# A change to a kernel

A Trainium2 kernel in raw Bass. Each change is traced through the code before it is run; then its result is given, and at the end why.

## The inputs

From the reference program:

~~~python
D_MODEL = 1024
BATCH = 1
SEQ = 256
DEPTH = 1
N_META = 16
EPS = 1e-6
SB_HEADS = 8
SB_HEAD_DIM = D_MODEL // 16
SB_WIDTH = SB_HEADS * SB_HEAD_DIM
SB_BLOCK = 128
GLA_HEADS = 4
GLA_DV = D_MODEL // 8
GLA_DK = GLA_DV // 2
GLA_WIDTH = GLA_HEADS * GLA_DV
GLA_KW = GLA_HEADS * GLA_DK
GLA_GATE_RANK = 16
GLA_TAU = 16.0
GLA_CHUNK = 64
MIX_WIDTH = SB_WIDTH + GLA_WIDTH
IN_SPLITS = [SB_WIDTH, SB_WIDTH, SB_WIDTH, GLA_KW, GLA_KW, GLA_WIDTH, GLA_WIDTH, GLA_GATE_RANK]
IN_COLS = sum(IN_SPLITS)
PEER_HEADS = 8
PEER_NKEYS = 128
PEER_TOPK = 16
PEER_QDIM = 128
PEER_HALF = PEER_QDIM // 2
N_EXPERTS = PEER_NKEYS * PEER_NKEYS
PEER_BLOCK = 256
N_HEADS = 8
HEAD_DIM = 128
ATTN_WIDTH = N_HEADS * HEAD_DIM
N_IDX_HEADS = 8
IDX_DIM = 64
TOPK_MAX = 256
CONV_WIDTH = D_MODEL
CONV_K = 3
D_FF = ((8 * D_MODEL // 3 + 255) // 256) * 256
Q_BLOCK = 128
IDX_SCALE = (N_IDX_HEADS ** -0.5) * (IDX_DIM ** -0.5)
PROJ_WIDTH = int(sum(_PROJ_SIZES))
_drawn_inputs = setup_inputs
def setup_inputs(seed=0):
    out = dict(first_inputs(seed))
    for name, value in second_inputs(seed + 1).items():
        if name != "x":
            out[name + "_2"] = value
    return out
def setup_inputs(seed=0):
    import zlib
    import numpy as np
    out = dict(_drawn_inputs(seed))
    spreads = {}
    factors = {'norm_ffn_g_2': 4.068, 'norm_final_g_2': 2.824}
    for name, (base, spread) in spreads.items():
        noise = np.random.default_rng([zlib.crc32(name.encode()), seed]).standard_normal(out[name].shape)
        drawn = base * np.exp(spread * noise) if base else spread * noise
        out[name] = __import__('jax').numpy.asarray(drawn.astype(out[name].dtype))
    for name, factor in factors.items():
        out[name] = (out[name] * factor).astype(out[name].dtype)
    return out
~~~

## The kernel

This version passes the check below. Parts that the changes do not touch are left out, as marked.

~~~python
import math
from contextlib import ExitStack
import numpy as np
import concourse.bass as bass
from concourse import mybir
F32 = mybir.dt.float32
F32R = mybir.dt.float32r
BF16 = mybir.dt.bfloat16
U32 = mybir.dt.uint32
ALU = mybir.AluOpType
ACT = mybir.ActivationFunctionType
AX = mybir.AxisListType
P = 128
D = 1024
C = D // P
META = 16
REAL = 256
T = META + REAL
EPS = 1e-6
SB_HEADS, SB_DIM = 8, 64
GLA_HEADS, GLA_DK, GLA_DV = 4, 64, 128
# ... lines 22 to 29 left out
ROW = 2 * D
# ... lines 31 to 34 left out
IDX_HEADS, IDX_DIM = 8, 64
KEEP = min(256, T // 4)
IDX_SCALE = (IDX_HEADS ** -0.5) * (IDX_DIM ** -0.5)
CONV_K = 3
D_FF = ((8 * D // 3 + 255) // 256) * 256
# ... lines 40 to 42 left out
COLS = 128
# ... lines 44 to 54 left out
        at += n
    return first, dict(counts), at
FIRST, COUNT, BLOCKS = stages()
SMALL = {}
_at = 0
for _name, _n in (("glr", C * GLA_RANK), ("gate_up", GLA_HEADS * GLA_DK), ("norm1", C), ("norm2", C),
                  ("norm_ffn", C), ("sb_norm", 4),
                  ("gla_norm", 4), ("b_gate", 2), ("conv", CONV_K * C)):
    SMALL[_name] = (_at, _n)
# ... lines 64 to 70 stand in the diff
                  ("w_in_2_values_0", 8), ("w_in_2_features", 44), ("w_in_2_values", 4),
                  ("w_in_2_gates", 16), ("w_conv_out_2", 8), ("w_attn_out_2", 8), ("w_out_2", 8), ("w_gate_up_2", 2 * FF)):
    TILE0[_name] = _at
    _at += _n
BANKS = 4
WORK = 30020
TILES = _at
EARLY_AT, EARLY_STEP = SLOTS // 2 + 42, 10
BANK = [g % 2 if g < TILE0["w_out"] or 0 <= g - TILE0["w_peer_q"] < 8 else g % 2 + 2 if 0 <= g - TILE0["w_in_2_values_0"] < 8
# ... lines 80 to 84 left out
VALUE_AT = [512, 768, 0, 256]
SKIP_2 = [META] * 4 + [META - CONV_K + 1] * 16 + [META] * 8 + [0] * 8 + [META] * 8
PAIR = 2 * META
OWN_FROM = 6
OWN = (0, 5, 10, 15, 20, 26, 32)
def build(nc, stream, rows_dram, small_dram, keys_dram, kiwi_dram, gain_dram, x_dram, gain_rows_dram, meta_2_dram, out_dram):
    with ExitStack() as ctx:
        def sb(name, shape, dt=F32):
            return ctx.enter_context(nc.sbuf_tensor(name, shape, dt))
        def sem(name):
            return ctx.enter_context(nc.semaphore(name))
        ps = ctx.enter_context(nc.psum_tensor("ps", [P, 8, 512], F32))
        work = sb("work", [P, WORK])
        ring = sb("ring", [P, RING, BLOCK])
        res = sb("res", [P, C, T])
        w_hi = sb("w_hi", [P, RING, BLOCK], F32R)
        w_lo = sb("w_lo", [P, RING, BLOCK], F32R)
        x_hi = sb("x_hi", [P, C * T], F32R)
        x_lo = sb("x_lo", [P, C * T], F32R)
        x_peer = sb("x_peer", [P, C * REAL], F32R)
        peer_root = sb("peer_root", [P, 2])
        keys_sb = sb("keys_sb", [P, KEYS_COLS])
        small = sb("small", [P, SMALL_COLS])
        norm1_gain = sb("norm1_gain", [P, C])
        ones = sb("ones", [P, P])
        eps = sb("eps", [P, 1])
        zeros = sb("zeros", [P, P])
        ident = sb("ident", [P, P])
# ... lines 113 to 119 stand in the diff
        spare = sb("spare", [P, 2 * T])
        var, rstd = spare[:, 0:T], spare[:, T:2 * T]
        def tokens_of(x, n):
            return x[:, 0:C * n].rearrange("p (c t) -> p c t", c=C)
        x_parts = {n: (tokens_of(x_hi, n), tokens_of(x_lo, n)) for n in (T, REAL)}
        def view(name):
            at, n = SMALL[name]
            return small[:, at:at + n]
        glr_w = view("glr").rearrange("p (c n) -> p c n", c=C)
# ... lines 129 to 140 left out
        one = carve([("feat", 16 * T), ("ones_t", T), ("vtok", 3 * D), ("kbd", 4 * P), ("vbd", 512),
# ... lines 142 to 148 left out
        for name, n in (("gx", 2 * T), ("dq", 2 * REAL), ("eqm", 2 * REAL), ("eqw", 2 * P), ("km", 2 * PAIR), ("kx", 2 * P)):
# ... lines 150 to 175 left out
        sqh, rh = one["ke"], one["qall"][:, 0:2 * D].rearrange("p (k n) -> p k n", k=2)
# ... lines 177 to 185 left out
        for name, n in (("qp", PH * REAL), ("sc", CHAINS * 2 * NKEYS), ("v", 2 * TOPK), ("cand", SPREAD),
# ... lines 187 to 190 left out
                        ("diag", DIAGS * P), ("product", 2 * D), ("scaled", D), ("normed", D), ("stats", 24)):
# ... lines 192 to 196 left out
        sc = route["sc"].rearrange("p (c n) -> p c n", c=CHAINS)
        diag = route["diag"].rearrange("p (d n) -> p d n", d=DIAGS)
        expert = route["expert"].bitcast(U32)
        two = carve([("feat2", 60 * T), ("v2", D), ("kidup", T), ("wi", 16), ("score", 2 * T),
                     ("rel", 2 * T), ("selb", 2 * T), ("top8", 16), ("vis", 144), ("lm", 2 * T), ("pr", 2 * (META + T)),
                     ("stat", 4 * 16), ("pT", 2 * W), ("ya", C * REAL), ("yc", C * REAL),
                     ("yco", C * REAL)])
        kiwi_w = two["ya"][:, 0:KIWI_COLS].rearrange("p (c n) -> p c n", c=C)
        feat2 = two["feat2"].rearrange("p (n t) -> p n t", n=60)
# ... lines 206 to 211 stand in the diff
        pT = two["pT"].rearrange("p (t n) -> p t n", t=2)
        ya = two["ya"].rearrange("p (c t) -> p c t", c=C)
        yc = two["yc"].rearrange("p (c t) -> p c t", c=C)
        yco = two["yco"].rearrange("p (c t) -> p c t", c=C)
        QI, CU, CC, CB, KF, QF, GA, GB = 0, *range(4, 60, 8)
        ffa = carve([("ffa", FF * REAL), ("sg", 2 * REAL), ("up", 2 * REAL), ("out", 2 * D), ("gain", D), ("final_sq", 2 * D), ("final", 8)])
        hidden = ffa["ffa"].rearrange("p (n t) -> p n t", n=FF)
        sg = ffa["sg"].rearrange("p (n t) -> p n t", n=2)
# ... lines 220 to 225 left out
        landed = [sem(f"landed{i}") for i in range(RING)]
        block_begun, w_hi_ready, w_lo_ready = sem("block_begun"), sem("w_hi_ready"), sem("w_lo_ready")
        x_hi_ready, x_lo_ready = sem("x_hi_ready"), sem("x_lo_ready")
        keys_landed, kiwi_landed = sem("keys_landed"), sem("kiwi_landed")
        x_landed = [sem(f"x_landed{i}") for i in range(4)]
        small_landed, stored = sem("small_landed"), sem("stored")
        zeroed, consts = sem("zeroed"), sem("consts")
        vec_step, act_step, pool_step = sem("vec_step"), sem("act_step"), sem("pool_step")
        tile_ready = sem("tile_ready")
        tile_taken = [sem(f"tile_taken{i}") for i in range(BANKS)]
        squares_ready, folded, sum_ready, root_ready, normed = (
            sem(n) for n in ("squares_ready", "folded", "sum_ready", "root_ready", "normed"))
        glr_ready, glr_taken, gate_logits_ready, gate_biased, gate_soft = (
            sem(n) for n in ("glr_ready", "glr_taken", "gate_logits_ready", "gate_biased",
                             "gate_soft"))
        kbd_ready, z0_ready, z_ready, z_taken, soft_ready, sp_ready, s_ready, d_ready, a_ready = (
            sem(n) for n in ("kbd_ready", "z0_ready", "z_ready", "z_taken", "soft_ready", "sp_ready",
                             "s_ready", "d_ready", "a_ready"))
        vbd_ready, sb_out_ready, sb_mixed, pe_used_sp, sp_hi_ready, sp_lo_ready, exact_ready = (
            sem(n) for n in ("vbd_ready", "sb_out_ready", "sb_mixed", "pe_used_sp", "sp_hi_ready", "sp_lo_ready", "exact_ready"))
        z0_taken, q_zeroed = sem("z0_taken"), sem("q_zeroed")
        k_wide, wide_ready, wide_taken, mix_hi, mix_lo = (
            sem(n) for n in ("k_wide", "wide_ready", "wide_taken", "mix_hi", "mix_lo"))
        head_sq, head_sum, head_logged, head_rooted = (
            sem(n) for n in ("head_sq", "head_sum", "head_logged", "head_rooted"))
        q_exp_in, q_exp, q_decayed, k_exp, k_decayed, k_used = (
            sem(n) for n in ("q_exp_in", "q_exp", "q_decayed", "k_exp", "k_decayed", "k_used"))
        gla_masked, gla_out_ready, silu_ready, gla_mixed = (
            sem(n) for n in ("gla_masked", "gla_out_ready", "silu_ready", "gla_mixed"))
        residual, meta_values_ready = sem("residual"), sem("meta_values_ready")
        key_scores_ready, key_scores_taken, tops_shifted, tops_exp, experts_chosen, gates_ready = (
            sem(n) for n in ("key_scores_ready", "key_scores_taken", "tops_shifted", "tops_exp",
                             "experts_chosen", "gates_ready"))
        row_landed = [sem(f"row_landed{i}") for i in range(ROWS)]
        row_used, dotted, diag_ready, x_turned = (
            sem(n) for n in ("row_used", "dotted", "diag_ready", "x_turned"))
        gains_landed = sem("gains_landed")
        tok_scaled, tok_rooted, tok_kept, tok_normed, tok_turned, kept_turned, tok_squared, raw_squared = (
            sem(n) for n in ("tok_scaled", "tok_rooted", "tok_kept", "tok_normed", "tok_turned", "kept_turned", "tok_squared", "raw_squared"))
        early_hi, early_lo, xn_copied = sem("early_hi"), sem("early_lo"), sem("xn_copied")
        peer_hi, peer_lo, gained = sem("peer_hi"), sem("peer_lo"), sem("gained")
        peer_squared, peer_folded, peer_summed, peer_logged, peer_rooted, mix_lo_read = (
            sem(n) for n in ("peer_squared", "peer_folded", "peer_summed", "peer_logged", "peer_rooted", "mix_lo_read"))
        norm1_landed = sem("norm1_landed")
        meta_hi, meta_lo, glr_gained = sem("meta_hi"), sem("meta_lo"), sem("glr_gained")
        kiwi_ready, kiwi_taken, idx_ready, idx_taken = (
            sem(n) for n in ("kiwi_ready", "kiwi_taken", "idx_ready", "idx_taken"))
        logits_ready, masked_ready, probs_ready, probs_scaled, probs_turned, turned_taken = (
            sem(n) for n in ("logits_ready", "masked_ready", "probs_ready", "probs_scaled",
                             "probs_turned", "turned_taken"))
# ... lines 276 to 282 stand in the diff
            sem(n) for n in ("gain_landed", "down_ready", "final_step", "final_rooted", "out_ready"))
        X_MIX = 1
        X_CONV, X_ATTN = X_MIX + 1, X_MIX + 2
        HIDDEN0 = 2 * (X_ATTN + 1)
        AT_MIXED, AT_FFN = C, 2 * C
        def split_hi(act, b, turn=None):
            if b >= BLOCKS:
                return
            t, k = (0, b % RING) if turn is None else (turn, b % RING)
# ... lines 292 to 294 left out
            nc.scalar.activation(w_hi[:, k, :], ring[:, k, :], ACT.Copy).then_inc(w_hi_ready, 1)
# ... lines 296 to 302 left out
        def operand_hi(act, n, src, ready, value, each=1, halves=(0, 1), parts=None):
            parts = parts or x_parts[src.shape[2]]
            for half in halves:
# ... lines 306 to 308 left out
                nc.scalar.activation(parts[0][:, c, :], src[:, c, :], ACT.Copy).then_inc(x_hi_ready, 1)
# ... lines 310 to 369 left out
        def _(pool):
            g = nc.gpsimd
            for tile, value in ((ones[:, :], 1.0), (eps[:, :], EPS), (one["ones_t"], 1.0), (zeros[:, :], 0.0), (ident[:, :], 0.0),
# ... lines 373 to 379 left out
            g.affine_select(out=ident[:, :], in_=ident[:, :], compare_op=ALU.not_equal, fill=1.0, base=0,
# ... lines 381 to 383 left out
            v = one["rep"][0:PAIR, :].rearrange("p (h m) -> p h m", m=META)
# ... lines 385 to 394 left out
                                    pattern=[[1, n]], channel_multiplier=-1).then_inc(consts, 1)
            for n, (name, groups, size, inner) in enumerate((("bdtri", 8, META, META), ("blk64", 2, 64, 64),
                                                             ("bdm", 8, META, 64))):
                v = one[name].rearrange("p (g n) -> p g n", g=groups)
                g.affine_select(out=v, in_=v, compare_op=ALU.is_ge, fill=0.0, base=size - 1,
                                pattern=[[size, groups], [0, inner]],
                                channel_multiplier=-1).then_inc(pool_step, 1)
                pool.wait_ge(pool_step, n + 2)
                g.affine_select(out=v, in_=v, compare_op=ALU.is_ge, fill=0.0, base=0,
# ... lines 404 to 409 stand in the diff
                elif n == 8 or n % TOPK == 0:
                    pool.wait_ge(experts_chosen, n // TOPK + 2)
                if n >= ROWS:
                    pool.wait_ge(row_used, n - ROWS + 1)
                g.indirect_dma_start(
                    out=gathered[:, n % ROWS, :], out_offset=None, in_=rows_dram,
                    in_offset=bass.IndirectOffsetOnAxis(ap=expert[:, n:n + 1], axis=0)
                ).then_inc(row_landed[n % ROWS], 16)
            pool.wait_ge(dotted, SLOTS)
            g.memset(two["vis"], 0.0).then_inc(pool_step, 1)
# ... lines 420 to 425 stand in the diff
                g.tensor_tensor(yco[:, n, :], yco[:, n, :], feat2[:, GB + n, META:],
                                ALU.mult).then_inc(conv_gated, 1)
        QUERY_AT = {5: 6, 6: 14, 7: 22}
        AHEAD_AT = {8: 48, 9: 52}
        CONSTS = 12
        GLR_AFTER = 4
        @block.tensor
        def _(pe):
            mm = nc.tensor.matmul
# ... lines 435 to 476 left out
            def value_tile(b, g, j, first=0):
# ... lines 478 to 483 left out
                for c in range(C):
                    hi = w_hi[:, k:k + 2, c * P:(c + 1) * P]
                    lo = w_lo[:, k:k + 2, c * P:(c + 1) * P]
                    if j == 0:
                        i = mm(out[0:PAIR], x_meta[:, c, :, :], hi, start=c == 0, stop=False)
# ... lines 489 to 492 left out
                    if j == 0:
                        i = last = mm(out[0:PAIR], x_meta[:, c, :, :], lo, start=False, stop=c == C - 1)
# ... lines 495 to 527 left out
            def wide_scores():
                pe.wait_ge(q_decayed, 6)
                pe.wait_ge(k_wide, 3)
                for j in range(2):
                    mm(ps[:, 4, REAL * j:REAL * j + REAL], kx[:, j, :], qw[:, j, :, :, :], start=True, stop=True)
                    last = mm(ps[0:PAIR, 6 + j, :], km[:, j, :, :], qm[:, j, :, :, :], start=True, stop=True)
# ... lines 534 to 563 left out
            def suffix_sums(h):
# ... lines 565 to 579 left out
                mm(ps[:, 7, P:2 * P], ones[:, 0:P], sp_[:, h % 2, 2 * P:W], start=False, stop=True,
                   skip_group_check=True).then_inc(s_ready, 1)
# ... lines 582 to 587 left out
            def meta_values(half):
# ... lines 589 to 593 left out
                cols = slice(256 * half, 256 * half + 256)
                mm(ps[:, 5, cols], one["rep"][0:PAIR, :], vtok[0:PAIR, 0, cols], start=True,
                   stop=True).then_inc(meta_values_ready, 1)
            def gla_values():
                tiles_are_taken(pe, TILE0["w_in_values"] + 6)
                pe.wait_ge(gla_masked, 4)
                for h in range(GLA_HEADS):
                    o = ps[:, 2 + h // 2, 256 * (h % 2):256 * (h % 2) + 256]
                    cols = slice(512 + GLA_DV * h, 512 + GLA_DV * h + GLA_DV)
                    mm(o, vtok[:, 1, cols], A[:, h, 0:2 * P], start=True, stop=False)
                    mm(o[:, P:2 * P], vtok[:, 2, cols], A[:, h, 2 * P:W], start=False, stop=False)
                    last = mm(o, vtok[0:PAIR, 0, cols], A0[0:PAIR, h, :], start=False, stop=True)
# ... lines 606 to 612 left out
            def sb_values(half):
# ... lines 614 to 619 left out
                for h in range(4 * half, 4 * half + 4):
                    o = ps[64 * (h % 2):64 * (h % 2) + 64, 4 + h // 4, 256 * (h // 2 % 2):256 * (h // 2 % 2) + 256]
                    cols = slice(64 * h, 64 * h + 64)
                    i = mm(o, vtok[:, 1, cols], zm[:, h, 0:2 * P], start=True, stop=False)
                    if h in (4, 5):
                        i.then_inc(block_begun, 1)
                    mm(o[:, P:2 * P], vtok[:, 2, cols], zm[:, h, 2 * P:W], start=False, stop=False)
                    last = mm(o, one["vbd"][:, cols], zm[:, 8, 0:2 * P], start=False, stop=True)
# ... lines 628 to 691 left out
            def turn_tokens(t, bank):
                for c in range(C):
                    last = nc.tensor.transpose(ps[:, bank + c // 4, P * (c % 4):P * (c % 4) + P],
                                               xn2[:, c, P * t:P * t + P], ident[:, :])
# ... lines 696 to 728 left out
            def sum_squares():
                pe.wait_ge(peer_folded, 1)
                for t in range(2):
                    last = mm(ps[:, 7, t:t + 1], var[:, P * t:P * t + P], ones[:, 0:1], start=t == 0, stop=True,
                              skip_group_check=True)
# ... lines 734 to 738 left out
            def open_rows(t):
                for c in range(C):
                    mm(ps[:, Y_BANK[t] + c // 4, P * (c % 4):P * (c % 4) + P],
                       res[:, c, META + P * t:META + P * t + P], ident[:, :], start=c % 4 == 0, stop=False,
                       skip_group_check=True)
            def add_row(n):
                t, k = n // (SLOTS // 2), n % (SLOTS // 2)
                pe.wait_ge(diag_ready, n + 1)
                for j in range(2):
                    last = mm(ps[:, Y_BANK[t] + j, :], diag[:, n % DIAGS, :],
                              gathered[:, n % ROWS, D + 512 * j:D + 512 * j + 512],
                              start=False, stop=k == SLOTS // 2 - 1, skip_group_check=True)
                last.then_inc(row_used, 1)
            def turn_normed(half, at):
                pe.wait_ge(tok_normed, at)
                for c in range(4 * half, 4 * half + 4):
                    last = nc.tensor.transpose(ps[:, 6 + half, P * (c % 4):P * (c % 4) + P],
                                               route["normed"][:, P * c:P * c + P], ident[:, :])
                last.then_inc(tok_turned, 1)
            def turn_meta():
# ... lines 759 to 761 left out
                for c in range(C):
                    last = nc.tensor.transpose(ps[:, 6, META * c:META * c + META],
                                               route["normed"][0:META, P * c:P * c + P], ident[0:META, 0:META])
                last.then_inc(tok_turned, 1)
            def turn_kept(t):
                pe.wait_ge(tok_kept, t + 1)
                for c in range(C):
                    last = nc.tensor.transpose(ps[:, KEPT_BANK[t] + c // 4, P * (c % 4):P * (c % 4) + P],
                                               route["scaled"][:, P * c:P * c + P], ident[:, :])
# ... lines 771 to 812 left out
                if 0 <= m < 6 * EARLY_STEP and m % EARLY_STEP == 0:
                    t = m // EARLY_STEP
                    value_tile(FIRST["w_in_2_values_0"] + t // 2 * 2, TILE0["w_in_2_values_0"] + t, t % 2,
                               0 if t % 2 else 2 if t else 1)
            for t in (6, 7):
                value_tile(FIRST["w_in_2_values_0"] + 6, TILE0["w_in_2_values_0"] + t, t % 2, 0 if t % 2 else 2)
            def open_sums(chunks):
                for c in chunks:
                    tile_is_taken(pe, TILE0["w_out_2"] + c)
# ... lines 822 to 828 stand in the diff
                k = b % RING
                hi, lo = (x_hi[:, at:at + P] for at in (2 * k * REAL + P * t, (2 * k + 1) * REAL + P * t))
                first = None
                for x, w in ((hi, w_hi), (hi, w_lo), (lo, w_hi)):
                    for j in halves:
                        last = mm(ps[:, 4 + 2 * t + j, :], x, w[:, k, 512 * j:512 * j + 512],
                                  start=False, stop=True, skip_group_check=True)
                        first = last if first is None else first
                return first, last
            pe.wait_ge(early_hi, 3)
            pe.wait_ge(early_lo, 3)
            for half in range(2):
                turn_normed(half, 4 + half)
            b0, g0 = FIRST["w_in_2_features"], TILE0["w_in_2_features"]
            for n in range(4):
                column_block(b0 + n, g0 + n, T, operand=X_MIX if n == 0 else None, skip=SKIP_2[n], owed=n == 0)
                if n == 0:
                    turn_kept(1)
            xn = tokens_of(sq_late, T)
            pe.wait_ge(kiwi_landed, 16)
# ... lines 849 to 859 stand in the diff
                if n % 2 == 0:
# ... lines 861 to 867 stand in the diff
                rows = slice(64 * (h % 2), 64 * (h % 2) + 64)
                mm(ps[:, 4 + n % 2, 0:seen], feat2[rows, QI + h // 2, META + P * t:META + P * t + P],
                   two["kidup"][rows, 0:seen], start=True, stop=True).then_inc(idx_ready, 1)
            for n in range(3, 11, 2):
                with pe.Fori(n, n + 2) as i:
                    for k in range(RING):
                        column_block(b0 + k, g0 + k, T, i, i, skip=SKIP_2[n * RING])
            value_blocks("w_in_2_values", (2,))
            def attention_scores(n):
# ... lines 877 to 882 left out
            def attention_turn(n):
# ... lines 884 to 889 left out
                last = nc.tensor.transpose(turned[0:PAIR, 0:P], p[:, 0:PAIR], ident[:, :])
                for c in range(t + 1):
                    last = nc.tensor.transpose(turned[:, P * (c + 1):P * (c + 2)],
                                               p[:, PAIR + P * c:PAIR + P * (c + 1)], ident[:, :])
                last.then_inc(probs_turned, 1)
            def attention_values(n):
                t, h = n // 8, n % 8
                pe.wait_ge(turned_taken, n + 1)
                if n >= 8 and n % 4 == 0:
# ... lines 899 to 911 stand in the diff
                    column_block(b0 + n, g0 + n, T, owed=n == 0, skip=META)
                else:
                    column_block(FIRST["w_conv_out_2"] + n - 16, TILE0["w_conv_out_2"] + n - 16, REAL,
                                 operand=X_CONV if n == 16 else None)
                if n == 0:
                    tiles_are_taken(pe, g0)
                if n >= 2:
                    attention_values(n - 2)
                if 1 <= n < 17:
# ... lines 921 to 952 left out
        def _(act):
# ... lines 954 to 962 left out
            def root(k):
# ... lines 964 to 967 left out
                link(a(rstd[:, 0:n], ps[:, norm_bank(k), 0:n], ACT.Ln, scale=1.0 / D, bias=eps[:, 0:1]))
                a(rstd[:, 0:n], rstd[:, 0:n], ACT.Exp, scale=-0.5).then_inc(root_ready, 1)
            def take(g, out, tokens, turn=0, rows=P):
                act.wait_ge(tile_ready, turn + g + 1)
                a(out, bank_of(g)[0:rows, 0:tokens], ACT.Copy).then_inc(tile_taken[BANK[g]], 1)
# ... lines 973 to 989 left out
            def gate_softness():
                act.wait_ge(gate_biased, 2)
                link(a(gl, gx, ACT.Abs))
                link(a(gl, gl, ACT.Exp, scale=-1.0))
                a(gl, gl, ACT.Ln, bias=1.0).then_inc(gate_soft, 1)
            def decays():
# ... lines 996 to 1002 left out
                for j in range(2):
                    a(km[:, j, 0, :], bcum[:, j, 0:META], ACT.Exp, scale=-1.0, bias=bcum[:, j, META - 1:META])
                for j in range(2):
                    i = a(kx[:, j, :], bcum[:, j, META:META + P], ACT.Exp, scale=-1.0,
                          bias=bcum[:, j, META + P - 1:META + P])
                i.then_inc(q_exp, 1)
            def own_decay(n):
# ... lines 1010 to 1014 left out
                a(ke[:, n % KEY_BUFS, :], bcum[:, j, at:at + P], ACT.Exp, scale=-1.0,
                  bias=bcum[:, j, mid:mid + 1]).then_inc(k_exp, 1)
            def take_wide():
                act.wait_ge(wide_ready, 1)
                for j in range(2):
                    a(A[:, 2 * j:2 * j + 2, P:2 * P].rearrange("p e (i s) -> p e i s", s=SUB),
                      ps[:, 4, REAL * j:REAL * j + REAL].rearrange("p (i e s) -> p e i s", e=2, s=SUB),
                      ACT.Copy).then_inc(wide_taken, 1)
                    a(A0[0:PAIR, 2 * j:2 * j + 2, :].rearrange("p e (i s) -> p e i s", s=SUB),
                      ps[0:PAIR, 6 + j, :].rearrange("p (i e s) -> p e i s", e=2, s=SUB),
                      ACT.Copy).then_inc(wide_taken, 1)
            a(x_meta[:, :, 0, :], tokens_of(sq1, T)[:, :, 0:META], ACT.Copy).then_inc(meta_hi, 1)
# ... lines 1027 to 1039 left out
            def softness(n, cols):
# ... lines 1041 to 1046 left out
                s = soft[:, n % 2, 0:cols]
                link(a(s, zm[:, n, 0:cols], ACT.Abs))
                link(a(s, s, ACT.Exp, scale=-1.0))
                a(s, s, ACT.Ln, bias=1.0).then_inc(soft_ready, 1)
            def sums_hi(n):
# ... lines 1052 to 1054 left out
                a(sp_hi[:, n % 2, :], sp_[:, n % 2, :], ACT.Copy).then_inc(sp_hi_ready, 1)
            def weights(n, cols):
                act.wait_ge(d_ready, n + 1)
                a(zm[:, n, 0:cols], zm[:, n, 0:cols], ACT.Exp).then_inc(a_ready, 1)
# ... lines 1059 to 1061 left out
            def head_root(k, part, src, width):
                act.wait_ge(head_sum, k + 1)
                a(part, src, ACT.Ln, scale=1.0 / width, bias=eps[:, 0:1]).then_inc(head_logged, 1)
                act.wait_ge(head_logged, k + 1)
                a(part, part, ACT.Exp, scale=-0.5).then_inc(head_rooted, 1)
            def two_banks(x):
                return x.rearrange("p (b n) -> p b n", b=2)
            def mixed_hi(c, ready, at):
                act.wait_ge(ready, at)
                a(x_parts[REAL][0][:, c, :], mix[:, c, :], ACT.Copy).then_inc(mix_hi, 1)
            for s in range(16):
# ... lines 1073 to 1076 left out
                else:
# ... lines 1078 to 1081 left out
                    if n % 2 == 0:
                        cols = VALUE_AT[n // 3]
                        rows = P if n % 3 else PAIR
                        take(TILE0["w_in_values"] + n, vtok[0:rows, n % 3, cols:cols + 2 * COLS], 2 * COLS, rows=rows)
# ... lines 1086 to 1100 left out
            def query_hi(n):
                tile_is_taken(act, TILE0["w_out"] + n)
                a(peer_x[0][:, n, :], res[:, n, META:], ACT.Copy,
                  scale=small[:, gain2 + n:gain2 + n + 1]).then_inc(peer_hi, 1)
# ... lines 1105 to 1137 left out
            def take_scores(h):
                act.wait_ge(key_scores_ready, h + 1)
                a(sc[:, h:h + 9:8, :].rearrange("p t (x k) -> p t x k", x=2),
                  ps[:, 4:6, REAL * (h % 2):REAL * (h % 2) + REAL].rearrange("p x (t k) -> p t x k", t=2),
                  ACT.Copy).then_inc(key_scores_taken, 1)
            def take_query(h):
                take(TILE0["w_peer_q"] + h, qp[:, h, :], REAL)
            def gain_tokens(begin, end):
                for c in range(begin, end):
                    a(tokens_of(sq1, REAL)[:, c, :], res[:, c, META:], ACT.Copy,
                      scale=small[:, gain2 + c:gain2 + c + 1]).then_inc(gained, 1)
            def top_exp(c):
# ... lines 1150 to 1153 left out
                a(g, g, ACT.Exp, scale=peer_root[:, t:t + 1],
# ... lines 1155 to 1165 left out
            a(peer_root[:, :], ps[:, 7, 0:2], ACT.Ln, scale=1.0 / D, bias=eps[:, 0:1]).then_inc(peer_logged, 1)
            act.wait_ge(peer_logged, 1)
            a(peer_root[:, :], peer_root[:, :], ACT.Exp, scale=-0.5).then_inc(peer_rooted, 1)
# ... lines 1169 to 1173 left out
            def coefficient(n):
                act.wait_ge(dotted, n + 1)
                t = n // (SLOTS // 2)
                link(a(route["gelu"][:, n:n + 1], route["dot"][:, n:n + 1], ACT.Gelu, scale=peer_root[:, t:t + 1]))
                if n % TOPK == 0:
                    act.wait_ge(gates_ready, n // TOPK + 1)
                link(a(route["coef"][:, n:n + 1], route["gelu"][:, n:n + 1], ACT.Copy,
                       scale=route["gate"][:, n:n + 1]))
                if n >= DIAGS:
                    act.wait_ge(row_used, n - DIAGS + 1)
                a(diag[:, n % DIAGS, :], ident[:, :], ACT.Copy,
                  scale=route["coef"][:, n:n + 1]).then_inc(diag_ready, 1)
            stats = route["stats"].rearrange("p (t k) -> p t k", t=3)
            def token_squares(t):
                if t:
                    act.wait_ge(row_used, SLOTS)
                    a(gathered[:, 0, 0:512], ps[:, 5, :], ACT.Square, scale=D ** -0.5,
# ... lines 1191 to 1194 left out
                    link(a(gathered[:, 0, 512:D], ps[:, 4, :], ACT.Square, scale=D ** -0.5,
# ... lines 1196 to 1198 left out
                squared = route["sc"][:, 2 * NKEYS:2 * NKEYS + D]
                link(a(squared.rearrange("p (b n) -> p b n", b=2), ps[:, (2, 4)[t]:(2, 4)[t] + 2, :],
                       ACT.Square, scale=D ** -0.5, accum_out=stats[:, t, 0:1]))
            def first_root(t):
                link(a(stats[:, t, 2:3], stats[:, t, 0:1], ACT.Ln, bias=stats[:, 2, 3:4] if t else eps[:, 0:1]))
                link(a(stats[:, t, 3:4], stats[:, t, 2:3], ACT.Exp, scale=-1.0))
                link(a(stats[:, t, 4:5], stats[:, t, 2:3], ACT.Copy, scale=-0.5))
            def second_root(t):
                act.wait_ge(tok_squared, t + 1)
                link(a(stats[:, t, 5:6], stats[:, t, 1:2], ACT.Ln, scale=stats[:, t, 3:4], bias=eps[:, 0:1]))
                a(stats[:, t, 6:7], stats[:, t, 5:6], ACT.Exp, scale=-0.5,
                  bias=stats[:, t, 4:5]).then_inc(tok_rooted, 1)
                a(stats[:, t, 7:8], stats[:, t, 2:3], ACT.Exp, scale=-0.5).then_inc(tok_rooted, 1)
            def meta_root():
                act.wait_ge(gains_landed, 32)
                link(a(route["sc"][0:META, 2 * NKEYS + D:2 * NKEYS + 2 * D], meta_tok[:, :], ACT.Square, scale=D ** -0.5,
                       accum_out=stats[0:META, 2, 0:1]))
                link(a(stats[0:META, 2, 2:3], stats[0:META, 2, 0:1], ACT.Ln, bias=eps[0:META, 0:1]))
                a(stats[0:META, 2, 6:7], stats[0:META, 2, 2:3], ACT.Exp, scale=-0.5).then_inc(tok_rooted, 1)
# ... lines 1218 to 1223 left out
            def part_hi(at, half, tokens, signal):
                src, c = turned_part(half, tokens)
                act.wait_ge(tok_turned, at)
                a(x_parts[T][0][:, c, tokens], src, ACT.Copy).then_inc(signal, 1)
            def part_copy(half, tokens, signal, at):
                act.wait_ge(signal, at)
                src, c = turned_part(half, tokens)
                a(xn_late[:, c, tokens], src, ACT.Copy).then_inc(xn_copied, 1)
            def early_values(t):
                rows, cols = (P if t % 2 else PAIR), slice(2 * COLS * (t // 2), 2 * COLS * (t // 2) + 2 * COLS)
                take(TILE0["w_in_2_values_0"] + t, v2[t % 2][0:rows, cols], 2 * COLS, rows=rows)
            act.wait_ge(consts, CONSTS)
            for n in range(SLOTS):
# ... lines 1237 to 1266 left out
                elif n == SLOTS // 2 + 31:
                    part_copy(0, slice(0, META), early_lo, 3)
                    act.wait_ge(xn_copied, 3)
                    a(x_meta[:, :, 0, :], xn_late[:, :, 0:META], ACT.Copy).then_inc(meta_hi, 1)
# ... lines 1271 to 1281 left out
            act.dma_start(two["ya"][:, 0:KIWI_COLS], kiwi_dram).then_inc(kiwi_landed, 16)
# ... lines 1283 to 1289 left out
                part_copy(half, slice(META + P, T), x_lo_ready, 2 * X_MIX + half + 1)
            ahead(b0 + 1)
            for t in (6, 7):
                early_values(t)
            sq = tokens_of(sq_late, T)
            sq_r = tokens_of(sq_late, REAL)
            for n in range(4):
                if n > 1:
                    ahead(b0 + n)
# ... lines 1299 to 1310 stand in the diff
                        ahead(b0 + k, i)
                        skip = SKIP_2[n * RING]
                        take(g0 + k, feat2[:, i * RING + k, skip:], T - skip, i * RING)
            value_tiles("w_in_2_values", v2[2])
            stat = two["stat"]
            def probs(n):
                seen = META + P * (n // 8 + 1)
                act.wait_ge(masked_ready, n + 1)
                if n >= 2:
# ... lines 1320 to 1322 left out
            def turned(n):
# ... lines 1324 to 1327 left out
                link(a(pT[0:PAIR, n % 2, 0:P], ps[0:PAIR, 5, 0:P], ACT.Copy))
                end = P * (t + 2)
                a(pT[:, n % 2, P:end], ps[:, 5, P:end], ACT.Copy).then_inc(turned_taken, 1)
            def outputs(n):
                t, q = n // 2, n % 2
                act.wait_ge(attn_ready, 4 * (n + 1))
                a(ya[:, 4 * q:4 * q + 4, P * t:P * t + P],
                  ps[:, 6 + n % 2, :].rearrange("p (h m) -> p h m", h=4), ACT.Copy).then_inc(attn_taken, 1)
# ... lines 1336 to 1365 left out
            for n in range(8):
# ... lines 1367 to 1369 left out
                a(x_parts[REAL][0][:, n, :], ya[:, n, :], ACT.Copy).then_inc(peer_hi, 1)
            split_hi(act, b + 11)
            b, gain_at = FIRST["w_out_2"], SMALL["norm_ffn"][0]
            for n in range(8):
# ... lines 1374 to 1376 left out
                a(peer_x[0][:, n, :], res[:, n, META:], ACT.Copy,
                  scale=small[:, gain_at + n:gain_at + n + 1]).then_inc(peer_hi, 1)
# ... lines 1379 to 1396 left out
            def row_operand(src, b, turn=None):
                k = b % RING
                a(x_hi[:, 2 * k * REAL:(2 * k + 1) * REAL], src, ACT.Copy).then_inc(x_hi_ready, 1)
# ... lines 1400 to 1414 left out
            a(final_rstd[:, 0:1], final_sum[:, 0:1], ACT.Ln, scale=1.0 / D, bias=eps[:, 0:1]).then_inc(final_step, 1)
            act.wait_ge(final_step, 2)
            a(final_rstd[:, 0:1], final_rstd[:, 0:1], ACT.Exp, scale=-0.5).then_inc(final_rooted, 1)
# ... lines 1418 to 1420 left out
            a(half_mean, half_sum, ACT.Identity, scale=1.0 / D, bias=eps[:, 0:1]).then_inc(final_step, 1)
# ... lines 1422 to 1424 left out
            a(final_rstd[:, 1:2], final_sum[:, 1:2], ACT.Ln, scale=1.0 / D, bias=half_mean).then_inc(final_step, 1)
            act.wait_ge(final_step, 5)
            a(final_rstd[:, 1:2], final_rstd[:, 1:2], ACT.Exp, scale=-0.5).then_inc(final_rooted, 1)
            act.wait_ge(final_rooted, 2)
            act.wait_ge(half_gained, 1)
            a(out_tok[:, 1, 0:512], out_tok[:, 1, 0:512], ACT.Copy, scale=final_rstd[:, 1:2]).then_inc(half_ready, 1)
        @block.vector
        def _(dve):
# ... lines 1433 to 1498 left out
            def decayed_queries():
                dve.wait_ge(q_zeroed, 1)
# ... lines 1501 to 1528 left out
            def own_masks():
                dve.wait_ge(consts, CONSTS)
                dve.wait_ge(k_used, 2 * SUBS)
                for j in range(2):
                    for half in range(2):
                        cols = slice(2 * P * half, 2 * P * half + P)
                        tt(A[:, 2 * j:2 * j + 2, cols].rearrange("p e (i s) -> p e i s", s=SUB),
                           ps[:, 2 + j, REAL * half:REAL * half + REAL].rearrange("p (i e s) -> p e i s", e=2, s=SUB),
                           one["keep"][:, cols].rearrange("p (i s) -> p i s", s=SUB).unsqueeze(1).broadcast_to(
# ... lines 1538 to 1564 left out
            def softplus(n, cols):
# ... lines 1566 to 1568 left out
                stt(sp_[:, n % 2, 0:cols], zm[:, n, 0:cols], 0.0, soft[:, n % 2, 0:cols], ALU.max,
# ... lines 1570 to 1576 left out
            def log_weight(n, cols):
                dve.wait_ge(s_ready, n + 1)
                bank = 4 if n == 8 else 7
                tt(zm[:, n, 0:cols], zm[:, n, 0:cols], ps[:, bank, 0:cols], ALU.subtract).then_inc(d_ready, 1)
            def meta_value_blocks(half):
                cols = slice(256 * half, 256 * half + 256)
                dve.wait_ge(meta_values_ready, half + 1)
                tt(one["vbd"][:, cols], ps[:, 5, cols], one["bdm"][:, cols], ALU.mult).then_inc(vbd_ready, 1)
# ... lines 1585 to 1607 left out
            for s in range(16):
# ... lines 1609 to 1612 left out
                else:
# ... lines 1614 to 1617 left out
                    if n % 2:
                        cols = VALUE_AT[n // 3]
                        rows = P if n % 3 else PAIR
                        take(TILE0["w_in_values"] + n, vtok[0:rows, n % 3, cols:cols + 2 * COLS], 2 * COLS, rows=rows)
# ... lines 1622 to 1765 left out
            def dot(n):
# ... lines 1767 to 1773 left out
                v.tensor_tensor_reduce(
                    R["product"][:, D * (n % 2):D * (n % 2) + D], gathered[:, n % ROWS, 0:D],
# ... lines 1776 to 1798 left out
            def scale_sums(t):
                dve.wait_ge(row_used, SLOTS // 2 * (t + 1))
                dve.wait_ge(gains_landed, 32)
                if t:
                    for half in range(2):
                        if half:
                            dve.wait_ge(raw_squared, 1)
                        cols = slice(512 * half, 512 * half + 512)
                        tt(R["scaled"][:, cols], ps[:, 4 + half, :], gain_f[:, cols], ALU.mult).then_inc(tok_scaled, 1)
# ... lines 1808 to 1810 left out
            def square_scaled(t):
                dve.wait_ge(tok_scaled, 2 * t + 1)
                v.tensor_tensor_reduce(R["normed"], R["scaled"], R["scaled"], 1.0 / D, 0.0, ALU.mult, ALU.add,
                                       stats[:, t, 1:2]).then_inc(tok_squared, 1)
            def norm_tokens(t):
                dve.wait_ge(tok_rooted, (2, 4)[t])
                for half in range(2):
                    cols = slice(512 * half, 512 * half + 512)
                    stt(R["normed"][:, cols], R["scaled"][:, cols], stats[:, t, 6:7], gain_mix[:, cols], ALU.mult,
# ... lines 1820 to 1886 left out
            ahead(FIRST["w_in_2_values_0"] + 6)
            b0, g0 = FIRST["w_in_2_features"], TILE0["w_in_2_features"]
            for half in range(2):
                part_lo(half, slice(META + P, T), x_hi_ready, 2 * X_MIX + half + 1, x_lo_ready)
            ahead(FIRST["w_in_2_values_0"] + 7)
            ahead(b0)
            keep_tokens(1)
            ahead(b0 + 1)
            for half in range(2):
# ... lines 1896 to 1902 stand in the diff
                for h in range(IDX_HEADS):
                    n = 8 * t + h
                    if n % 2 == 0 and n:
                        ahead(b0 + 4 + n // 2)
                    dve.wait_ge(idx_ready, n + 1)
                    out = score[:, t, 0:seen] if h == 0 else rel[:, n % 2, 0:seen]
                    ts(out, ps[:, 4 + n % 2, 0:seen], 0.0, two["wi"][:, n:n + 1], ALU.max,
                       ALU.mult).then_inc(idx_taken, 1)
                    dve.wait_ge(idx_taken, n + 1)
# ... lines 1912 to 1914 left out
                link(tt(part, part, two["vis"], ALU.add))
            top8 = two["top8"]
            b = b0 + 12
            for t in range(2):
# ... lines 1919 to 1929 left out
                link(tt(part, part, two["vis"], ALU.add))
# ... lines 1931 to 1947 left out
            value_tiles("w_in_2_values", v2[2])
            stat = two["stat"]
# ... lines 1950 to 1959 left out
            def scale_probs(n):
# ... lines 1961 to 1963 left out
                link(ts(pr[:, n % 2, 0:META], pr[:, n % 2, META:PAIR], stat[:, 48 + n:49 + n], None, ALU.mult))
# ... lines 1965 to 2083 left out
def kernel(**inputs):
    import concourse.bacc as bacc
    from concourse.bass_utils import run_bass_kernel_spmd
    a = {k: np.asarray(v) for k, v in inputs.items()}
    w1, w2 = a["w_in"][0], a["w_in_2"][0]
    o1 = np.cumsum([0, 512, 512, 512, 256, 256, 512, 512, 16])
    o2 = np.cumsum([0, 1024, 1024, 1024, 512, 64, 8, 1024, 1024, 1024, 1024, 1024])
    def cut(w, o, *ids):
        return np.concatenate([w[:, o[i]:o[i + 1]] for i in ids], axis=1)
    gate = a["w_gate_2"][0].reshape(D, FF // 2, 1, 2 * COLS)
    up = a["w_up_2"][0].reshape(D, FF // 2, 1, 2 * COLS)
    gate_up = np.concatenate([gate, up], axis=2).reshape(D, 2 * D_FF)
    stream = np.concatenate([
# ... lines 2097 to 2109 left out
    ], axis=0)
    assert stream.shape == (BLOCKS, P, BLOCK)
    def features(w):
        return w.reshape(C, P, -1).transpose(1, 0, 2).reshape(P, -1)
    ki, wi = cut(w2, o2, 4), cut(w2, o2, 5)
    keys = np.concatenate([a["sub_keys1"][0].transpose(2, 0, 1), a["sub_keys2"][0].transpose(2, 0, 1)])
    parts = {
        "glr": features(cut(w1, o1, 7)),
        "gate_up": np.concatenate([a["w_gate_up"][0]] * (P // GLA_RANK)),
        "norm1": features(a["norm1_g"][0]), "norm2": features(a["norm2_g"][0]),
        "norm_ffn": features(a["norm_ffn_g_2"][0]),
        "sb_norm": a["sb_norm_g"][0].reshape(4, P).T, "gla_norm": a["gla_norm_g"][0].reshape(4, P).T,
        "b_gate": a["b_gate_up"][0].reshape(2, P).T,
        "conv": a["conv_w_2"][0].reshape(CONV_K * C, P).T,
    }
    small = np.concatenate([parts[k].reshape(P, n) for k, (_, n) in SMALL.items()], axis=1)
# ... lines 2126 to 2132 stand in the diff
              "meta_2": a["meta_tokens_2"],
              "tokens": np.ascontiguousarray(features(tokens.T))}
    nc = bacc.Bacc("TRN2", target_bir_lowering=False, num_devices=1,
                   dynamic_dma_scratch_size=2048)
    dram = {k: nc.dram_tensor(f"in_{k}", v.shape, F32, kind="ExternalInput").ap() for k, v in arrays.items()}
    out = nc.dram_tensor("out_dram", (P, C * REAL), F32, kind="ExternalOutput").ap()
    build(nc, dram["stream"], dram["rows"], dram["small"], dram["keys"], dram["kiwi"], dram["gain"], dram["tokens"], dram["gain_rows"], dram["meta_2"], out)
    r = run_bass_kernel_spmd(nc, [{f"in_{k}": v for k, v in arrays.items()}], core_ids=[0])
    got = r.results[0]["out_dram"]
    return np.ascontiguousarray(got.reshape(P, 2, D).transpose(1, 0, 2)).reshape(1, REAL, D)
~~~

## The check

Each version is built for the chip and then run in the instruction-level simulator with its race detector on. The run must end, and the outputs must be finite and agree with the reference within bounds. A version can fail by a data race, a semaphore race, a deadlock, NaN or inf, wrong values, a read of memory that it has not written, or a refusal by the build. The simulator fills memory that was never written with NaN and refuses most reads of bytes that still belong to an earlier tile.

## Change 1, to the kernel above

~~~diff
--- before.py
+++ after.py
@@ -64,7 +64,7 @@
     _at += _n
 SMALL_COLS = _at
 KEYS_COLS = PH * NKEYS
-KIWI_COLS = C * (2 * IDX_DIM + IDX_HEADS)
+KIWI_COLS = C * (IDX_DIM + IDX_HEADS)
 TILE0 = {}
 _at = 0
 for _name, _n in (("w_in_features", 16), ("w_in_values", 12), ("w_out", 8), ("w_peer_q", 8),
@@ -113,7 +113,7 @@
         iota = sb("iota", [P, NKEYS])
         gain_rows = sb("gain_rows", [P, 2 * D])
         gain_f, gain_mix = gain_rows[:, 0:D], gain_rows[:, D:2 * D]
-        meta_both = sb("meta_both", [PAIR, D])
+        meta_both = sb("meta_both", [P, D])
         meta_tok = meta_both[0:META, :]
         x_meta_parts = sb("x_meta_parts", [P, C * PAIR], F32R)
         x_meta = x_meta_parts[:, :].rearrange("p (c r m) -> p c r m", c=C, r=2)
@@ -206,6 +206,7 @@
         v2 = (meta_both[:, :], keys_sb[:, :], two["v2"])
         score = two["score"].rearrange("p (t n) -> p t n", t=2)
         rel = two["rel"].rearrange("p (t n) -> p t n", t=2)
+        wi_rows = two["rel"][IDX_DIM:IDX_DIM + IDX_HEADS, 0:REAL]
         selb = two["selb"].rearrange("p (t n) -> p t n", t=2)
         lm = two["lm"].rearrange("p (t n) -> p t n", t=2)
         pr = two["pr"].rearrange("p (t n) -> p t n", t=2)
@@ -276,7 +277,8 @@
         attn_ready, attn_taken, conv_ready, sigmoid_ready, conv_gated, mixed_ready = (
             sem(n) for n in ("attn_ready", "attn_taken", "conv_ready", "sigmoid_ready", "conv_gated",
                              "mixed_ready"))
-        vis_ready = sem("vis_ready")
+        wi_turned, wi_taken = sem("wi_turned"), sem("wi_taken")
+        vis_ready, padded = sem("vis_ready"), sem("padded")
         gate_silu, hidden_ready = sem("gate_silu"), sem("hidden_ready")
         half_squared, half_gained, half_ready = sem("half_squared"), sem("half_gained"), sem("half_ready")
         gain_landed, down_ready, final_step, final_rooted, out_ready = (
@@ -404,6 +406,11 @@
                                 pattern=[[-size, groups], [-1 if name == "bdtri" else 0, inner]],
                                 channel_multiplier=1).then_inc(consts, 1)
             g.memset(one["qall"], 0.0).then_inc(q_zeroed, 1)
+            pool.wait_ge(q_zeroed, 1)
+            g.memset(meta_both[PAIR:2 * PAIR, :], 0.0).then_inc(padded, 1)
+            pool.wait_ge(padded, 1)
+            g.memset(meta_both[2 * PAIR:P, :], 0.0).then_inc(padded, 1)
+            pool.wait_ge(padded, 2)
             for n in range(SLOTS):
                 if n == 0:
                     pool.wait_ge(experts_chosen, 1)
@@ -420,6 +427,11 @@
             pool.wait_ge(pool_step, 5)
             g.affine_select(out=two["vis"], in_=two["vis"], compare_op=ALU.is_ge, fill=NEG, base=META,
                             pattern=[[-1, META + P]], channel_multiplier=1).then_inc(vis_ready, 1)
+            pool.wait_ge(vis_ready, 1)
+            g.memset(pT[PAIR:2 * PAIR, :, 0:P], 0.0).then_inc(padded, 1)
+            pool.wait_ge(padded, 3)
+            g.memset(pT[2 * PAIR:P, :, 0:P], 0.0).then_inc(padded, 1)
+            pool.wait_ge(padded, 4)
             pool.wait_ge(sigmoid_ready, 4)
             for n in range(C):
                 tile_is_taken(pool, TILE0["w_conv_out_2"] + n)
@@ -822,7 +834,7 @@
                     for t in range(2):
                         mm(ps[:, 4 + 2 * t + c // 4, P * (c % 4):P * (c % 4) + P],
                            res[:, c, META + P * t:META + P * t + P], ident[:, :], start=c % 4 == 0, stop=True,
-                           skip_group_check=True)
+                           is_transpose=True, skip_group_check=True)
             def row_tile(b, t, turn=0, n=0, halves=(0, 1)):
                 parts_ready(b, turn)
                 pe.wait_ge(x_lo_ready, turn * RING + (n + 1))
@@ -849,11 +861,7 @@
             pe.wait_ge(xn_copied, 5)
             pe.wait_ge(residual, 4)
             for c in range(C):
-                mm(ps[:, 4, 0:T], kiwi_w[:, c, 0:P], xn[:, c, :], start=c == 0, stop=c == C - 1)
-            for t in range(2):
-                for c in range(C):
-                    last = mm(ps[:, 5, 8 * t:8 * t + 8], xn[:, c, META + P * t:META + P * t + P],
-                              kiwi_w[:, c, P:P + IDX_HEADS], start=c == 0, stop=c == C - 1)
+                last = mm(ps[0:IDX_DIM + IDX_HEADS, 4, 0:T], kiwi_w[:, c, :], xn[:, c, :], start=c == 0, stop=c == C - 1)
             last.then_inc(kiwi_ready, 1)
             for n in range(16):
                 t, h = n // 8, n % 8
@@ -861,7 +869,11 @@
                     column_block(b0 + 4 + n // 2, g0 + 4 + n // 2, T, skip=SKIP_2[4 + n // 2])
                 if n == 0:
                     tiles_are_taken(pe, g0 + 4)
-                    pe.wait_ge(kiwi_taken, 2)
+                    pe.wait_ge(kiwi_taken, 3)
+                    for u in range(2):
+                        last = nc.tensor.transpose(ps[:, 5, T + IDX_HEADS * (u + 2):T + IDX_HEADS * (u + 3)], wi_rows[:, P * u:P * u + P],
+                                                   ident[IDX_DIM:IDX_DIM + IDX_HEADS, IDX_DIM:IDX_DIM + IDX_HEADS])
+                    last.then_inc(wi_turned, 1)
                 elif n > 1:
                     pe.wait_ge(idx_taken, n - 1)
                 seen = META + P * (t + 1)
@@ -899,13 +911,14 @@
                     pe.wait_ge(attn_taken, n // 4 - 1)
                 o = ps[:, 6 + n // 4 % 2, P * (h % 4):P * (h % 4) + P]
                 cols = slice(P * h, P * h + P)
-                mm(o, v2[0][:, cols], pT[0:PAIR, n % 2, 0:P], start=True, stop=False)
+                mm(o, v2[0][:, cols], pT[:, n % 2, 0:P], start=True, stop=False)
                 for c in range(t + 1):
                     last = mm(o, v2[1 + c][:, cols], pT[:, n % 2, P * (c + 1):P * (c + 2)], start=False,
                               stop=c == t)
                 last.then_inc(attn_ready, 1)
             b0, g0 = FIRST["w_in_2_gates"], TILE0["w_in_2_gates"]
             pe.wait_ge(idx_taken, 16)
+            pe.wait_ge(padded, 4)
             attention_scores(0)
             for n in range(18):
                 if n < 16:
@@ -1299,12 +1312,16 @@
                 take(g0 + n, feat2[:, n, SKIP_2[n]:], T - SKIP_2[n])
             ahead(b0 + 4)
             act.wait_ge(kiwi_ready, 1)
-            a(two["kidup"], ps[:, 4, 0:T], ACT.Copy).then_inc(kiwi_taken, 1)
-            a(two["wi"], ps[:, 5, 0:16], ACT.Copy, scale=IDX_SCALE).then_inc(kiwi_taken, 1)
+            for half in range(2):
+                a(two["kidup"][IDX_DIM * half:IDX_DIM * half + IDX_DIM, :], ps[0:IDX_DIM, 4, 0:T], ACT.Copy).then_inc(kiwi_taken, 1)
+            a(wi_rows, ps[IDX_DIM:IDX_DIM + IDX_HEADS, 4, META:T], ACT.Copy, scale=IDX_SCALE).then_inc(kiwi_taken, 1)
             for n in range(4, 12):
                 if n > 4:
                     ahead(b0 + n)
                 take(g0 + n, feat2[:, n, SKIP_2[n]:], T - SKIP_2[n])
+                if n == 4:
+                    act.wait_ge(wi_turned, 1)
+                    a(two["wi"], ps[:, 5, T + 16:T + 32], ACT.Copy).then_inc(wi_taken, 1)
             for n in range(3, 11, 2):
                 with act.Fori(n, n + 2) as i:
                     for k in range(RING):
@@ -1896,7 +1913,7 @@
                 take_kept(1, half)
             for n in range(2, 5):
                 ahead(b0 + n)
-            dve.wait_ge(kiwi_taken, 2)
+            dve.wait_ge(wi_taken, 1)
             dve.wait_ge(vis_ready, 1)
             for t in range(2):
                 seen = META + P * (t + 1)
@@ -2126,7 +2143,7 @@
     tokens = np.concatenate([a["meta_tokens"], a["x"][0]])
     arrays = {"stream": stream, "rows": np.concatenate([a["expert_u"][0], a["expert_v"][0]], axis=1), "small": np.ascontiguousarray(small),
               "keys": np.ascontiguousarray(keys.reshape(P, -1)),
-              "kiwi": np.ascontiguousarray(features(np.concatenate([ki, ki, wi], axis=1))),
+              "kiwi": np.ascontiguousarray(features(np.concatenate([ki, wi], axis=1))),
               "gain": np.ascontiguousarray(np.broadcast_to(a["norm_final_g_2"], (P, D))),
               "gain_rows": np.ascontiguousarray(np.broadcast_to(
                   np.concatenate([a["norm_f_g"], a["norm_mix_g_2"][0]]), (P, 2 * D))),
~~~

### Trace

1. The hunks in order.
- `KIWI_COLS` drops from 8·136 = 1088 to 8·72 = 576; touches `kiwi_w` and the kiwi DMA.
- `meta_both` grows from 32 to 128 partitions.
- New view `wi_rows` = `rel` partitions 64..71, columns 0..255.
- New semaphores `wi_turned`, `wi_taken`, `padded`.
- Pool: two memsets of `meta_both[32:64]` and `[64:128]`, `padded` 1 and 2.
- Pool: two memsets of `pT[32:64]` and `pT[64:128]`, columns 0..127 of both slots, `padded` 3 and 4.
- `open_sums`: `is_transpose=True` on the identity matmul into banks 4..7.
- PE: one matmul group into `ps[0:72, 4, 0:T]`; the group into bank 5 is removed.
- PE: `kiwi_taken` 3, two transposes into bank 5, `wi_turned`.
- `attention_values`: the first matmul reads all 128 rows of `pT` and `v2[0]`; PE waits `padded` 4.
- ACT: three copies out of bank 4, then one copy from bank 5 into `wi` with `wi_taken`.
- DVE waits `wi_taken` 1 in place of `kiwi_taken` 2.
- Host: `kiwi` holds `[ki, wi]`.

2. Shapes. `features` of a [1024, 72] array gives [128, 576], equal to `KIWI_COLS`. `kiwi_w[:, c, :]` is [128, 72], `xn[:, c, :]` is [128, 272], and the output is [72, 272] fp32, 1088 bytes, inside one bank. `start=c == 0` opens the group once. Rows 0..63 are the keys and rows 64..71 the head weights. `meta_both` keeps 4096 bytes per partition, so SBUF does not grow.

3. The ACT copies of bank 4. After `act.wait_ge(kiwi_ready, 1)`: half 0 copies partitions 0..63 to `kidup[0:64]`, half 1 copies 0..63 to `kidup[64:128]`, and the third copies `ps[64:72, 4, 16:272]` to `wi_rows`, [8, 256] on both sides. `kiwi_taken` reaches 3, all from ACT, and the PE waits for 3 before it overwrites bank 4 at n = 0. Half 1 starts input and output on different quadrant boundaries, 0 and 64; the Trainium skill does not say whether ScalarE refuses that, so a build risk stays.

4. Were the bytes of `wi_rows` free? `rel` is carved from `work`, which the routing phase used. The writer waits on `kiwi_ready`, which the PE raises after all `add_row` matmuls and `residual` 4; `kidup`, from the same carve, is written at the same point. The layout of the routing carve is left out, so which earlier buffer lay under `rel` cannot be named.

5. The new transposes. u = 0 writes columns 272+16 = 288..295, u = 1 writes 296..303. ACT reads `T + 16:T + 32` = 288..303, so `wi[:, 8t + h]` holds head h for token tile t, the index `n = 8 * t + h` that DVE uses. Both operands start on partition 64, `ident[64:72, 64:72]` is an 8×8 identity, and `IDX_SCALE` was applied in step 3. The read of `wi_rows` follows `kiwi_taken` 3. DVE's first write of `rel[:, 1, ...]` (n = 1) and of `rel[:, 0, ...]` (n = 2) follow `wi_taken`, which follows `wi_turned`, so the alias is closed. Earlier users of bank 5: the removed group wrote it after the same `xn_copied` 5 and `residual` 4 waits, which remain.

6. Bank 5 between the PE and ACT. The index matmuls write `ps[:, 4 + n % 2, 0:seen]`. The waits by trip:
- n = 0: `tiles_are_taken`, `kiwi_taken` 3, transposes, then a matmul into bank 4.
- n = 1: neither `n == 0` nor `n > 1` holds, `n % 2` is 1, so no wait at all; the matmul writes `ps[:, 5, 0:144]` with `start=True`.
- n = 2: `idx_taken` 1, bank 4.
- n = 3: `idx_taken` 2, bank 5.
- n = 9: `idx_taken` 8, bank 5, columns 0..271.
- n = 15: `idx_taken` 14.

Is ACT's read `a(two["wi"], ps[:, 5, T + 16:T + 32], ...)` ordered against the n = 1 write? ACT reads after `wi_turned` 1, raised before the n = 0 matmul. Between the transposes and the n = 1 matmul the PE waits on nothing; it never waits on `wi_taken`. Its first dependence on that copy is `idx_taken` 1 at n = 2, through DVE's `wi_taken` wait. Conversely ACT does not wait on `idx_ready`. Before the change `kiwi_taken` 2 covered ACT's read of bank 5 ahead of n = 0; that cover is gone.

The columns are disjoint, 0..143 against 288..303, but both accesses span all 128 partitions of bank 5. The Trainium skill, page "PSUM — Partial Sum Buffer", states that a TensorE write and a ScalarE read on one bank and quadrant collide even at disjoint columns, and that PSUM has to be guarded by bank. The pair is unordered on every schedule and also close in time: ACT reads once its `take(g0 + 4)` is done and the transposes have finished. This is a bank conflict.

7. ACT's read against DVE's read of bank 5 at n = 1: DVE waits `wi_taken` 1 first, so these are ordered. Deadlock? ACT's `take(g0 + 4)` follows the three `kiwi_taken` increments; the PE's `tiles_are_taken(pe, g0 + 4)` needs takes that ACT issues before `wi_turned`. DVE issues `ahead(b0 + n)` up to 4 before its wait, so the block for g0 + 4 has its operands. No cycle forms in the printed lines.

8. `meta_both` padding. Rows 32..127 are zeroed at the start, the two memsets separated by `padded` waits, and read only after `pe.wait_ge(padded, 4)`. `early_values` writes rows 0..31 only, `meta_tok` rows 0..15. All four increments come from Pool with a wait after each, so each count has one meaning.

9. `pT` padding. The memsets follow `pool.wait_ge(dotted, SLOTS)` and `vis_ready` 1 only. `pT` is in `work`; buffers of the routing carve such as `normed`, `scaled` and `diag` stay in use after the last dot. Whether `pT` overlaps them depends on sizes that are left out, so this is open. ACT writes `pT[0:PAIR, n % 2, 0:P]` and columns from 128 on, disjoint from the padded region. Zero rows times zero rows add nothing to the sum.

10. `open_sums` as transposes. `start=c % 4 == 0` clears the bank once, later writes find clear bits and overwrite. The same PSUM page notes that an fp32 transpose sets the written-bits on its outputs, so `row_tile` with `start=False` adds onto the residual. The value written is the same as with the identity matmul.

11. Weighing. Values, shapes and semaphore counts hold. The certain fault is step 6: the n = 1 matmul into bank 5 and ACT's read of bank 5 have no ordering. Possible earlier faults are a refusal of the shifted copy or of a flagged transpose at build, and the unseen overlap of step 9, which would also be a data race. The placement at disjoint columns leaves a chance that a byte-level check stays silent, but the forecast is a PSUM bank conflict reported as a data race.

Verdict before the run: it fails with a data race (chance of passing: 30 in 100).

### Result

The version failed with a data race.

~~~text
PsumBankConflict: PSUM bank conflict (core 0): Activation READ(ps) and the earlier PE WRITE(ps) both use PSUM bank 5, partitions 0-31, and nothing orders them: the earlier instruction is PE instruction #2107 and engine Activation is only synchronized with PE instructions through #2105.
Prior Instruction I-3979 :  PE Matmult out=[dt.float32@ps_set+2560:[[4096, 128], [1, 144]]] in=[dt.float32@work_set+1938624:[[30020, 64], [1, 144]], dt.float32@work_set+1921296:[[30020, 64], [1, 128]]] start_tensor_calc=True stop_tensor_calc=True tile_size=(64, 128) tile_position=(64, 0)  update:S[idx_ready]++1
Current Instruction I-8880 : ACT Activation wait:S[wi_turned]>=1 out=[dt.float32@work_set+17616:[[30020, 128], [1, 16]]] in=[dt.float32@ps_set+2848:[[4096, 128], [1, 16]], 0, 1, 0] func=ActivationFunctionType.Copy  update:S[wi_taken]++1
~~~

## Trying a fix

Step 6 found this: PE #2107 (I-3979) writes `ps_set+2560`, bank 5 columns 0 to 143, while ACT I-8880 reads column 288 onward at `ps_set+2848`, synchronized with PE only through #2105. The n = 1 matmul needs the missing `wi_taken` wait; waiting there leaves the bank 4 matmul free.

~~~diff
--- before.py
+++ after.py
@@ -875,4 +875,6 @@
                                                    ident[IDX_DIM:IDX_DIM + IDX_HEADS, IDX_DIM:IDX_DIM + IDX_HEADS])
                     last.then_inc(wi_turned, 1)
+                elif n == 1:
+                    pe.wait_ge(wi_taken, 1)
                 elif n > 1:
                     pe.wait_ge(idx_taken, n - 1)
~~~

The only `wi_taken` increment follows ACT's bank 5 read, so the wait orders the n = 1 write and every later one. ACT needs only `take(g0 + 4)` and `wi_turned`, both supplied before the wait, so no cycle forms. No count or space changes. The remaining risk is what the early stop hid: the zeroed rows of `pT`, the wider attention matmul and the transposes in `open_sums`. Passing is the likelier outcome. Chance of passing: 84 in 100.

The patched version passed the check.

The run confirms that the wait on `wi_taken` before the n = 1 matmul removes the conflict, and that nothing behind it fails the check; the patched version was not run on a chip. The patch cures the fault and keeps the whole change. It gives up the overlap of ACT's copy into `wi` with the n = 1 matmul. The same wait ahead of the n = 0 matmul would also do, but would hold back the bank 4 matmul too.

## Why change 1 failed

The deciding rule: two engines must be ordered per bank and quadrant, even at disjoint columns. The message applies it, and the Trainium skill, page "PSUM — Partial Sum Buffer", states it. In the kernel before the change the n = 1 matmul was protected by `pe.wait_ge(kiwi_taken, 2)`, which followed ACT's read of that bank. On a chip an overlap raises `PSUM_COLLISION` and can give the reader wrong `wi` values (not run).

The trace in hindsight. Step 6 decided it and holds. Steps 4 and 9 left the carve layout open; step 5 ("Earlier users of bank 5") and step 7 (no cycle) rested partly on left-out lines. The build accepted the shifted ACT copy of step 3 and the `is_transpose=True` matmul. The patch does not touch the `pT` memsets of step 9, and the patched version passed in the simulator, so the checker found no race there. The doubt of step 11 is settled: the check goes by bank, not by bytes.

To carry over. When a change parks a small result in spare columns of a PSUM bank that a matmul loop also writes, run the first trips of the loop and find a wait that orders the other engine's read against each matmul into the same quadrants of that bank. Disjoint columns in one bank and quadrant do not separate two engines.
